# A change to a kernel

A Trainium2 kernel in raw Bass. Each change is traced through the code before it is run; then its result is given, and at the end why.

## The inputs

From the reference program:

~~~python
D_MODEL = 1024
BATCH = 1
SEQ = 512
DEPTH = 1
CHUNK = 64
N_MEM = 256
MIX_WIDTH = D_MODEL
M_WIDTH = MIX_WIDTH // 2
M_HEADS = 4
M_HDIM = M_WIDTH // M_HEADS
M_CONV = 4
F_BIAS_LO = 3.0
F_BIAS_HI = 6.0
R_WIDTH = MIX_WIDTH - M_WIDTH
R_HDIM = 64
R_HEADS = R_WIDTH // R_HDIM
R_DECAY_LORA = 64
R_AAA_LORA = 64
R_GATE_LORA = 160
DECAY_SCALE = math.exp(-0.5)
X_HEADS = 4
X_HDIM = D_MODEL // X_HEADS
D_FF = 2816
FFN_CONV = 3
NORM_EPS = 1e-6
GN_EPS = 64e-5
M_COLS = 4 * M_WIDTH + 2 * M_HEADS
R_COLS = 3 * R_WIDTH + R_DECAY_LORA + R_AAA_LORA + R_GATE_LORA
IN_COLS = M_COLS + R_COLS
MEM_LEN = 256
ROPE_THETA = 500000.0
EPS = 1e-6
NEG = -1e30
Q_BLOCK = 128
N_BRANCH = 3
BRANCH_WIDTH = 512
A_HEADS = 8
A_HEAD_DIM = 64
A_ROT = A_HEAD_DIM // 4
IDX_HEADS = 8
IDX_DIM = 64
IDX_ROT = IDX_DIM // 4
TOPK_MAX = 256
B_HEADS = 8
B_NOPE = 64
B_ROPE = 32
B_VDIM = 64
B_QK = B_NOPE + B_ROPE
B_Q_RANK = 384
B_KV_RANK = 256
M_HEAD_DIM = 128
_drawn_inputs = setup_inputs
def setup_inputs(seed=0):
    out = dict(first_inputs(seed))
    for name, value in second_inputs(seed + 1).items():
        if name != "x":
            out[name + "_2"] = value
    return out
def setup_inputs(seed=0):
    import zlib
    import numpy as np
    out = dict(_drawn_inputs(seed))
    spreads = {}
    factors = {'norm_mix': 2.811,
     'm_conv_b': 7.819,
     'm_norm_g': 6.73,
     'r_a0': 3.293,
     'r_kk': 8.0,
     'r_gn_g': 7.506,
     'r_gn_b': 6.72,
     'norm_x': 8.0,
     'norm_mem': 8.0,
     'norm_ffn': 3.866,
     'f_conv_b': 5.644,
     'norm_final': 2.756,
     'g_norm_2': 7.951,
     'g_qn_a_2': 8.0,
     'g_kn_a_2': 8.0,
     'g_cq_2': 8.0,
     'g_ckv_2': 8.0,
     'g_qn_b_2': 8.0,
     'g_kn_b_2': 8.0,
     'g_mem_2': 8.0,
     'g_qn_m_2': 8.0,
     'g_kn_m_2': 8.0}
    for name, (base, spread) in spreads.items():
        noise = np.random.default_rng([zlib.crc32(name.encode()), seed]).standard_normal(out[name].shape)
        drawn = base * np.exp(spread * noise) if base else spread * noise
        out[name] = __import__('jax').numpy.asarray(drawn.astype(out[name].dtype))
    for name, factor in factors.items():
        out[name] = (out[name] * factor).astype(out[name].dtype)
    return out
~~~

## The kernel

This version passes the check below. Parts that the changes do not touch are left out, as marked.

~~~python
import math
from collections import namedtuple
from contextlib import ExitStack, contextmanager
import numpy as np
import concourse.bass as bass
from concourse import mybir
F32 = mybir.dt.float32
F32R = mybir.dt.float32r
I32 = mybir.dt.int32
ALU = mybir.AluOpType
ACT = mybir.ActivationFunctionType
AX = mybir.AxisListType.X
P = 128
S = 512
D = 1024
DT = D // P
# ... lines 17 to 20 left out
NEG = -1e30
# ... lines 22 to 31 left out
XH, XHD = 4, 256
# ... lines 33 to 36 left out
AH, AHD, AROT = 8, 64, 16
# ... lines 38 to 52 left out
def padded(blocks, before=0):
# ... lines 54 to 96 left out
            plan.append(("branch", feature_tile("w_branch_2", m * P, P, BW, n * BW)))
# ... lines 98 to 213 left out
    def ge(self, n):
        return self.sem, self.base + n
    def all(self):
        return self.sem, self.base + self.total
class Kernel:
# ... lines 219 to 233 stand in the diff
    def sbuf(self, ctx, name, shape, dt=F32, high=False, streamed=False):
        size = -(-math.prod(shape[1:]) * 4 // 32) * 32
        phase = self.placed["parts"] if streamed else 0
        step = ROW if streamed else 32
        def begin(hole):
            return hole[1] - size - (hole[1] - size - phase) % step if high else hole[0] + (phase - hole[0]) % step
        fits = [(i, hole) for i, hole in enumerate(self.holes) if hole[0] <= begin(hole) <= hole[1] - size]
        i, hole = fits[-1 if high else 0]
        start = begin(hole)
        self.holes[i:i + 1] = [rest for rest in ((hole[0], start), (start + size, hole[1])) if rest[0] < rest[1]]
        ctx.callback(self.release, start, start + size)
        self.placed[name] = start
        return self.nc.alloc_sbuf_tensor_at(name, shape, dt, offset=start)
    def over(self, name, shape, dt, other, offset=0):
        return self.nc.alloc_sbuf_tensor_at(name, shape, dt, offset=self.placed[other] + offset)
    def release(self, start, end):
        holes = []
        for hole in sorted(self.holes + [(start, end)]):
# ... lines 252 to 333 left out
def feature_major(x, ktiles=DT, n=S):
    def emit(k, pe, t0, bank, arriving=None):
        for kt in range(ktiles):
            t = t0 + kt // 8
            if kt % 8 == 0:
                pe.wait_ge(*k.tile_ready(t))
            if arriving:
                pe.wait_ge(*arriving.ready(kt))
            hi, lo = k.slot(t)
            cols = slice((kt % 8) * P, (kt % 8 + 1) * P)
            last = product(k, bank[:, 0:n], Halves(hi[:, cols], lo[:, cols]), x[:, kt, 0:n], kt == 0, kt == ktiles - 1)
            if kt % 8 == 7 or kt == ktiles - 1:
                last.then_inc(k.tile_used, 1)
    return emit
# ... lines 348 to 354 stand in the diff
        count[job.engine] += 1
# ... lines 356 to 362 stand in the diff
                before(sp)
            k.prefetch(sp, k.used)
            if after:
                after(sp)
        @block.tensor
        def _(pe):
            if arriving:
                arriving.pe(pe)
            for i, (job, (t0, t1)) in enumerate(zip(jobs, slots)):
                assert all(k.plan[t][0] == job.name for t in range(t0, t1))
                if beside and i == beside_at[1]:
                    pe.wait_ge(*taken[jobs[beside.nt - 1].engine].ge(nth[beside.nt - 1]))
                    beside.pe_sums(pe)
                if beside and i == beside_at[2]:
                    if i > 4:
                        pe.wait_ge(*taken[jobs[4].engine].ge(nth[4]))
                    beside.pe_turns(pe)
                if i == 1 and arriving:
# ... lines 381 to 386 stand in the diff
            for i, (job, (t0, t1)) in enumerate(zip(jobs, slots)):
                if name == "act":
                    if beside and i in beside_at:
                        (beside.act_squares, beside.act_roots, beside.act_parts)[beside_at.index(i)](eng)
                    k.split_high(eng, t1 + LEAD)
                if job.engine == name:
                    eng.wait_ge(k.tile_used, t1)
                    job.take(eng, chain, k.banks[i % banks]).then_inc(*taken[name].inc())
                for j in ([i - 1] if i else []) + ([i] if i == len(jobs) - 1 else []):
                    if name == "act" and jobs[j].then:
                        eng.wait_ge(*taken[jobs[j].engine].ge(nth[j]))
                        jobs[j].then(eng)
        @block.scalar
        def _(act):
            if arriving:
# ... lines 402 to 408 left out
        def _(dve):
# ... lines 410 to 412 left out
            if beside:
                beside.dve(dve)
        @block.gpsimd
        def _(pool):
            if arriving:
                if slots[0][0]:
                    k.split_low(pool, slots[0][0] + LEAD)
                arriving.pool(pool)
            if beside:
                k.split_low(pool, slots[beside_at[0]][0] + LEAD)
                beside.pool_squares(pool)
                k.split_low(pool, slots[beside_at[2]][0] + LEAD)
                beside.pool_parts(pool)
            k.split_low(pool, k.used + LEAD)
class Background:
# ... lines 428 to 434 stand in the diff
        return (i - self.alone) % 6 if i >= self.alone else 6 + i % 2
    def pe(self, pe, steps):
        k = self.k
        for at in range(self.pe_at, min(self.pe_at + steps, DT * len(self.jobs))):
            i, kt = divmod(at, DT)
            t = self.tile(i)
            if kt == 0:
                assert k.plan[t][0] == self.jobs[i][0]
                pe.wait_ge(*k.tile_ready(t))
# ... lines 444 to 449 stand in the diff
            self.pe_at = at + 1
            if kt == DT - 1:
                last.then_inc(k.tile_used, 1)
                k.used += 1
    def tile(self, i):
        return self.first + i + (self.hole[1] if i >= self.hole[0] else 0)
    def take(self, act, i):
        act.wait_ge(self.k.tile_used, self.tile(i) + 1)
        self.k.nc.scalar.copy(self.jobs[i][1], self.k.banks[self.bank(i)]).then_inc(self.k.background_taken, 1)
    def act(self, act, steps):
        for at in range(self.act_at, min(self.act_at + steps, DT * len(self.jobs))):
            i, kt = divmod(at, DT)
            if kt == 0:
                if i:
# ... lines 464 to 473 stand in the diff
            @block.scalar
            def _(act):
                self.act(act, max(0, gating.tiles * DT + 1 - self.act_at))
                act.wait_ge(k.background_taken, self.taken + gating.tiles)
                gating.act_gated(act)
                if tables:
                    self.act(act, DT)
                    tables.act(act)
# ... lines 482 to 484 left out
            def _(dve):
                gating.dve(dve)
                if tables:
                    tables.dve(dve)
# ... lines 489 to 496 left out
class Idle:
    def pe(self, pe, steps):
        pass
    def act(self, act, steps):
        pass
def project_tokens(k, name, x, tokens, take, ktiles=DT, width=512, before=None):
# ... lines 503 to 506 left out
    out_taken = k.counter("bank_taken_act")
# ... lines 508 to 534 left out
class Norms:
# ... lines 536 to 543 left out
        self.tiles = [(g, first, last) + tile for g, (size, members) in enumerate(groups)
                      for first, last, tile in [(m == 0, m == len(members) - 1, t) for m, t in enumerate(members)]]
# ... lines 546 to 569 left out
        self.tiles = [tile[:4] + (dst[:, i, :],) + tile[5:] for i, tile in enumerate(self.tiles)]
# ... lines 571 to 575 left out
    def all_ready(self, pe):
        for i in range(max(0, len(self.tiles) - 2), len(self.tiles)):
            pe.wait_ge(*self.ready(i))
    def act(self, act, beside=None):
# ... lines 580 to 584 left out
    def act_squares(self, act, beside=None, begin=0, end=MAX_ROWS):
        k, nc, G, n, nt, per, tiles = self.k, self.k.nc, self.named, self.n, self.nt, self.per, self.tiles
# ... lines 587 to 600 left out
        k, nc, G, n, nt, per, tiles = self.k, self.k.nc, self.named, self.n, self.nt, self.per, self.tiles
# ... lines 602 to 606 left out
        k, nc, G, n, nt, per, tiles = self.k, self.k.nc, self.named, self.n, self.nt, self.per, self.tiles
# ... lines 608 to 617 left out
        k, nc, G, n, nt, per, tiles = self.k, self.k.nc, self.named, self.n, self.nt, self.per, self.tiles
# ... lines 619 to 630 left out
        k, nc, G, n, nt, per, tiles = self.k, self.k.nc, self.named, self.n, self.nt, self.per, self.tiles
# ... lines 632 to 640 left out
        k, nc, G, n, nt, per, tiles = self.k, self.k.nc, self.named, self.n, self.nt, self.per, self.tiles
# ... lines 642 to 652 left out
        k, nc, G, n, nt, per, tiles = self.k, self.k.nc, self.named, self.n, self.nt, self.per, self.tiles
# ... lines 654 to 686 left out
        k, nc, G, n, nt, per, tiles = self.k, self.k.nc, self.named, self.n, self.nt, self.per, self.tiles
# ... lines 688 to 696 left out
    def dve(self, dve, beside=None):
# ... lines 698 to 703 left out
        k, nc, G, n, nt, per, tiles = self.k, self.k.nc, self.named, self.n, self.nt, self.per, self.tiles
# ... lines 705 to 721 left out
        k, nc, G, n, nt, per, tiles = self.k, self.k.nc, self.named, self.n, self.nt, self.per, self.tiles
# ... lines 723 to 746 left out
        k, nc, G, n, nt, per, tiles = self.k, self.k.nc, self.named, self.n, self.nt, self.per, self.tiles
# ... lines 748 to 806 left out
class Gating:
    def __init__(self, k, y, z, sg, dst, tiles):
        self.k, self.y, self.z, self.sg, self.dst, self.tiles = k, y, z, sg, dst, tiles
    def act_gated(self, act):
        G = self.k.counter
        for t in range(self.tiles):
            self.k.nc.scalar.activation(self.z[:, t, :], self.z[:, t, :], ACT.Silu).then_inc(*G("silu_ready").inc())
# ... lines 814 to 819 stand in the diff
            self.k.nc.scalar.activation(self.sg[:, m, :], self.sg[:, m, :], ACT.Sigmoid).then_inc(*G("gate_ready").inc())
    def dve(self, dve):
        for t in range(self.tiles):
            dve.wait_ge(*self.k.counter("silu_ready").ge(t + 1))
            self.k.nc.vector.tensor_tensor(self.z[:, t, :], self.y[:, t, :], self.z[:, t, :],
                                           ALU.mult).then_inc(*self.k.counter("gated_ready").inc())
        for t in range(self.tiles):
            dve.wait_ge(*self.k.counter("high_made").ge(t + 1))
            self.k.nc.vector.tensor_tensor(self.dst.lo[:, t, :], self.z[:, t, :], self.dst.hi[:, t, :].bitcast(F32),
                                           ALU.subtract).then_inc(*self.k.counter("low_made").inc())
class Splitting:
    def __init__(self, k, src, dst, tiles):
        self.k, self.src, self.dst, self.tiles = k, src, dst, tiles
    def ready(self, t):
        return self.k.counter("low_made").ge(t + 1)
    def all_ready(self, pe):
        pe.wait_ge(*self.ready(self.tiles - 1))
# ... lines 837 to 841 left out
    def dve(self, dve):
        for t in range(self.tiles):
            dve.wait_ge(*self.k.counter("high_made").ge(t + 1))
            self.k.nc.vector.tensor_tensor(self.dst.lo[:, t, :], self.src[:, t, :], self.dst.hi[:, t, :].bitcast(F32),
                                           ALU.subtract).then_inc(*self.k.counter("low_made").inc())
# ... lines 847 to 849 left out
    def __init__(self, name, x, bank, engine, take, n=S, ktiles=DT):
        self.name, self.x, self.engine, self.do_take, self.n, self.ktiles = name, x, engine, take, n, ktiles
        self.tiles, self.banks = -(-ktiles // 8), [bank]
# ... lines 853 to 861 left out
    def __init__(self, name, x, tokens, banks, dst, ktiles=DT, width=512):
        self.name, self.x, self.banks, self.dst, self.ktiles, self.width = name, x, banks, dst, ktiles, width
        self.engine, self.nt, self.per = "act", tokens // P, SLOT // width
        self.tiles = ktiles // self.per
# ... lines 866 to 877 left out
class Fill:
    def __init__(self, k, jobs, arriving=None, first=None, early=None):
        self.k, self.jobs, self.arriving, self.at_pe, self.at_act = k, jobs, early or arriving, 0, 0
# ... lines 881 to 888 left out
    def taken(self, j):
        return self.counters[self.jobs[j].engine].ge(sum(job.engine == self.jobs[j].engine for job in self.jobs[:j + 1]))
    def pe(self, pe, steps):
        k = self.k
        for j, i in self.plan[self.at_pe:self.at_pe + steps]:
            job = self.jobs[j]
            t, ends = self.first[j] + job.steps[i][0], job.steps[i][1]
            if i == 0:
                before = {self.jobs[b].engine: b for b in range(j) if set(self.jobs[b].banks) & set(job.banks)}
                for b in before.values():
                    pe.wait_ge(*self.taken(b))
# ... lines 900 to 903 left out
            if j == 0 and self.arriving:
                pe.wait_ge(*self.arriving.ready(i))
# ... lines 906 to 939 left out
        tiles = [k.x[:, i, :] for i in range(4)] + [q[:, i, :] for q in qk for i in range(2)] + [k.y[:, i, :] for i in (6, 7)]
# ... lines 941 to 991 left out
def mlstm(k, h_in, arriving, early, qk, v, o, rkv, wa, gd, lora, lora_g, pairs, rooms, core, raw, norm):
# ... lines 993 to 1012 left out
    jobs = []
    for i, name in enumerate(names):
        bank = FILLS[i % 2]
# ... lines 1016 to 1092 left out
    def norm_functions(act, h, step):
        if step == 0:
# ... lines 1095 to 1098 left out
            nc.scalar.activation(rs, k.banks[DEN], ACT.Square, scale=math.sqrt(EPS)).then_inc(*G("den_ready").inc())
# ... lines 1100 to 1119 left out
    def norm_end(dve, chain, h):
        chain(nc.vector.scalar_tensor_tensor(out=hm[:], in0=hm[:], scalar=k.vec("m_norm_g", h), in1=rs, op0=ALU.mult, op1=ALU.mult))
        dve.wait_ge(*fill.taken(names.index(f"o{h}")))
        nc.vector.tensor_tensor(y[:, h, :], hm[:], o[:, h, :], ALU.mult).then_inc(*normed.inc())
    def weigh(dve, chain, n):
        h, j = divmod(n, ST)
        ed = e[:, n % 4, 0:width[j]]
        dve.wait_ge(*expd.ge(n + 1))
        dve.wait_ge(*sent.ge(n + 1))
        chain(nc.vector.scalar_tensor_tensor(out=ed, in0=k.banks[SCORE[n % 2]][:, 0:width[j]], scalar=MHD ** -0.5, in1=ed,
                                             op0=ALU.mult, op1=ALU.mult))
        nc.vector.tensor_tensor(e[:, n % 4, 0:P], e[:, n % 4, 0:P], k.const("key_le_query"), ALU.mult).then_inc(*prob.inc())
# ... lines 1132 to 1140 left out
    with k.stage() as block:
# ... lines 1142 to 1155 left out
        def _(pe):
# ... lines 1157 to 1168 left out
            pe.wait_ge(*fill.taken(VALUES))
# ... lines 1170 to 1382 left out
def shifted(k, dve, chain, bank, dst, mu, tile, rows=P, at=0):
# ... lines 1384 to 1502 left out
        self.units = [b.rearrange("p (e u t) -> p e u t", e=2, u=ST) for b in k.banks]
# ... lines 1504 to 1516 left out
def rwkv_core(k, pairs, lanes, step_T, gain, gd, lora_g, rkv, norm):
# ... lines 1518 to 1581 left out
        for bank, left, right in ((lane.new, lane.invT, lane.tmp), (lane.newT, lane.tmp, lane.invT)):
# ... lines 1583 to 1653 left out
    def dve_masks(dve, g, nth, step):
# ... lines 1655 to 1657 left out
        if step < 2:
            dve.wait_ge(*C("product_ready").ge(3 * g + step + 1))
            for e in range(2):
                dst = (lane.lbk, lane.mbk)[step]
                nc.vector.tensor_tensor(dst[:, e], lane.units[lane.banks(g).products[step][e]],
                                        over(k.const(("before", "upto")[step]), 2, ST), ALU.mult).then_inc(*C("masked_ready").inc())
# ... lines 1664 to 1712 left out
        bank = k.banks[gate_bank[p]]
# ... lines 1714 to 1808 left out
def rwkv_outputs(k, ctx, state, step_T, gain, rkv, decay, norm):
    nc, G = k.nc, k.counter
    half = [slice(0, CH), slice(CH, P)]
    bank = [b[:, 0:PAIRS * CH].rearrange("p (q v) -> p q v", q=PAIRS) for b in k.banks]
# ... lines 1813 to 1832 left out
    with k.stage() as block:
        @block.sync
        def _(sp):
# ... lines 1836 to 1839 left out
            sp.wait_ge(k.small_landed, k.small)
# ... lines 1841 to 1866 left out
        def _(act):
# ... lines 1868 to 1872 left out
            for p in range(PAIRS):
                fill.act(act, 4)
                act.wait_ge(*G("sums_ready").ge(PAIRS + p + 1))
                nc.scalar.activation(square[p], k.banks[p], ACT.Sqrt, bias=k.vec("gn_eps"), scale=1.0 / RHD).then_inc(*G("root_ready").inc())
# ... lines 1877 to 1907 left out
def add_to_x(k, name, x, ktiles=DT, tiles=1, arriving=None, before=None, after=None):
    nc = k.nc
    project(k, [Job(name, feature_major(x, ktiles), "dve", lambda e, c, b, m=m: nc.vector.tensor_tensor(
        k.x[:, m, :], k.x[:, m, :], b, ALU.add), tiles) for m in range(DT)], arriving, before, after)
class Unit:
    def __init__(self, pairs, keys, value, width, out, row=0, mask=None, scale=None):
# ... lines 1914 to 1920 stand in the diff
    turned, copied, summed, taken = G("turned_ready"), G("turned_taken"), G("sum_ready"), G("out_taken")
    NS, NB = 4, 3
    TURN, SUM = 3, 4
    with ExitStack() as ctx:
# ... lines 1925 to 1933 stand in the diff
                        if i >= NB:
                            pe.wait_ge(*expd.ge(i - NB + 1))
# ... lines 1936 to 1939 left out
                        background.pe(pe, pace)
# ... lines 1941 to 1948 left out
                    if 0 <= i - SUM and (i - SUM) % ST == ST - 1:
                        m, h, un = i - SUM, (i - SUM) // ST, units[i - SUM]
                        pe.wait_ge(*copied.ge(m + 1))
                        if h:
                            pe.wait_ge(*taken.ge(h))
# ... lines 1954 to 1961 left out
            def _(dve):
                chain = Chain(dve, G("dve_step"))
                for i in range(n + 1):
                    if i < n:
# ... lines 1966 to 1977 left out
                        else:
                            chain(nc.vector.tensor_reduce(st[:, 0:1], src, AX, ALU.max))
                            nc.vector.tensor_scalar(st[:, 1:2], st[:, 0:1], -scale, None, ALU.mult).then_inc(*maxed.inc())
# ... lines 1981 to 1988 left out
            def _(act):
                for i in range(n + SUM):
                    if i < n:
# ... lines 1992 to 1996 left out
                        nc.scalar.activation(s[:, i % NS, 0:un.keys], src, ACT.Exp, bias=small[:, i % NS, 1:2],
                                             scale=1.0 if un.mask is not None else scale,
                                             accum_out=small[:, i % NS, 2:3]).then_inc(*expd.inc())
# ... lines 2000 to 2008 left out
                    if 0 <= i - SUM and (i - SUM) % ST == ST - 1:
# ... lines 2010 to 2012 left out
                        nc.scalar.copy(un.out, k.banks[5][rows, :] if len(un.value) == 1 else
                                       k.psum[:, 5:7, :]).then_inc(*taken.inc())
# ... lines 2015 to 2023 left out
def attend_pairs(k, units, values, outs, background):
# ... lines 2025 to 2027 left out
    turned, copied, summed, taken = G("turned_ready"), G("turned_taken"), G("sum_ready"), G("out_taken")
    NS, NB, STEPS = 2 * ST, 3, 2
    TURN, SUM, OUT = 3, 4, 5
    with ExitStack() as ctx:
        s = k.sbuf(ctx, k.fresh("scores"), [P, 2, P * ST * (ST + 1) // 2])
        pT = k.sbuf(ctx, k.fresh("probT"), [P, 2, ST, S])
        small = k.sbuf(ctx, k.fresh("row_stats"), [P, NS, 4])
# ... lines 2035 to 2039 left out
        with k.stage() as block:
            @block.tensor
            def _(pe):
                for j in range(n + SUM):
# ... lines 2044 to 2051 left out
                    if sums_pair(j):
                        p = (j - SUM) // ST
                        pe.wait_ge(*copied.ge(2 * (j - SUM) + 2))
                        if p:
                            pe.wait_ge(*taken.ge(p))
# ... lines 2057 to 2073 left out
            def _(dve):
                chain = Chain(dve, G("dve_step"))
                for j in range(n + 1):
                    if j < n:
                        un = units[j]
                        dve.wait_ge(*scored.ge(j + 1))
                        for e, (q, key, scale) in enumerate(un.heads):
# ... lines 2081 to 2083 left out
                            nc.vector.tensor_tensor_reduce(out=scores(j, e), in0=k.banks[u % NB][:, 0:un.keys], in1=un.mask,
                                                           scale=scale, scalar=-2 * NEG, op0=ALU.add, op1=ALU.min,
                                                           accum_out=small[:, u % NS, 1:2]).then_inc(*maxed.inc())
# ... lines 2087 to 2095 left out
            def _(act):
                for j in range(n + SUM):
                    if j < n:
                        un = units[j]
                        for e in range(2):
                            u = 2 * j + e
                            act.wait_ge(*maxed.ge(u + 1))
                            nc.scalar.activation(scores(j, e), scores(j, e), ACT.Exp, bias=small[:, u % NS, 1:2],
                                                 scale=-1.0, accum_out=small[:, u % NS, 2:3]).then_inc(*expd.inc())
                    background.act(act, 1)
                    if sums_pair(j):
                        p = (j - SUM) // ST
                        act.wait_ge(*summed.ge(p + 1))
                        nc.scalar.copy(outs[p], k.banks[OUT]).then_inc(*taken.inc())
# ... lines 2110 to 2125 left out
class LateNorm:
    def __init__(self, k, h, gain, root, squares, total, bank):
        self.k, self.h, self.gain, self.root, self.squares, self.total, self.bank = k, h, gain, root, squares, total, bank
    def act_tile(self, act, m, free=None):
# ... lines 2130 to 2132 left out
        if m == 0 and free:
            act.wait_ge(*free)
# ... lines 2135 to 2137 left out
    def act_root(self, act):
        k, G = self.k, self.k.counter
        act.wait_ge(*G("summed").ge(1))
        k.nc.scalar.activation(self.root, k.banks[self.bank], ACT.Sqrt, bias=k.vec("eps"), scale=1.0 / D).then_inc(*G("rooted").inc())
# ... lines 2142 to 2158 left out
def queries(k, ctx, yh, h, q):
# ... lines 2160 to 2168 left out
    def bank(job):
        return k.banks[job % BANKS]
    def freed(pe, job):
        if job - BANKS >= DT:
            pe.wait_ge(*G("value_taken").ge(job - BANKS - DT + 1))
        elif job >= BANKS:
            pe.wait_ge(*G("added").ge(job - BANKS + 1))
    with k.stage() as block:
# ... lines 2177 to 2192 left out
        def _(dve):
# ... lines 2194 to 2200 left out
            for t in range(DT):
                dve.wait_ge(k.tile_used, first + t + 1)
                nc.vector.tensor_tensor(q[:, t, :], bank(DT + t), late.root, ALU.mult).then_inc(*G("value_taken").inc())
# ... lines 2204 to 2216 left out
def memory_attention(k, x_ctx, y_ctx):
    nc = k.nc
    with ExitStack() as ctx:
        h = halves(k, ctx, k.fresh("h"), [P, DT, S], high=True)
        o_ctx = ctx.enter_context(ExitStack())
        key, value = k.x_key, k.x_value
        with ExitStack() as q_ctx:
            q = k.sbuf(q_ctx, "x_query", [P, DT, S])
            queries(k, y_ctx, halves(k, y_ctx, "y_parts", [P, DT, S]), h, q)
            y_ctx.close()
            o = k.sbuf(o_ctx, "x_out", [P, DT, S])
            units = []
            for head in range(XH):
                for t in range(ST):
                    tok = slice(t * P, (t + 1) * P)
# ... lines 2232 to 2238 stand in the diff
    mem = halves(k, ctx, k.fresh("memory_normed"), [P, DT, MEM])
    return mem, Norms(k, ctx, [(D, [(raw[:, t, :], mem[:, t, :], P, k.vec(gain, t)) for t in range(DT)])], MEM,
                      landed=lambda i: k.small_load(), tag="memory_", sum_bank=sum_bank, turn_bank=turn_bank)
def conv_glu(k, h, o, o_ctx):
    oh = halves(k, o_ctx, "x_out_parts", [P, DT, S])
    o_ctx.close()
    with ExitStack() as ctx:
        with ExitStack() as act_ctx:
# ... lines 2247 to 2257 left out
def add_and_glu(k, o, oh, h, act_t, gate, raw, root, start):
# ... lines 2259 to 2272 left out
    def bank(job):
        return k.banks[job % BANKS]
# ... lines 2275 to 2277 left out
    def taken_before(pe, job):
# ... lines 2279 to 2281 left out
        elif job == 0:
            pe.wait_ge(*G("value_taken").ge(FT - 2))
        elif job == LATER - 3:
            pe.wait_ge(*G("value_taken").ge(FT - 1))
        elif job == LATER - 2:
            pe.wait_ge(*G("value_taken").ge(FT))
    def freed(pe, job):
        if DT <= job - BANKS:
            f, half = divmod(job - BANKS - DT, 2)
            pe.wait_ge(*(G("value_taken") if half else G("gate_taken")).ge(f + 1))
        elif job >= BANKS:
            pe.wait_ge(*G("added").ge(job - BANKS + 1))
    def times_value(dve, f):
# ... lines 2295 to 2299 left out
        nc.vector.tensor_tensor(g, bank(gate_job(f) + 1), g, ALU.mult).then_inc(*G("value_taken").inc())
    with k.stage() as block:
# ... lines 2302 to 2387 left out
        def high(act, f):
            act.wait_ge(*G("value_taken").ge(f + 1))
            nc.scalar.copy(act_t.hi[:, f, :], gate[:, f % GATES, :]).then_inc(*G("act_high").inc())
        @block.scalar
        def _(act):
# ... lines 2393 to 2396 left out
                late.act_tile(act, m, G("low_made").ge(DT))
# ... lines 2398 to 2423 left out
            small = start.y[:, 2, :]
# ... lines 2425 to 2451 left out
        self.count, self.before = count, before
    def ge(self, n):
        return self.count.ge(self.before + n)
# ... lines 2455 to 2499 left out
        self.ctx, self.h_ctx, self.branch, self.at, self.index = (ExitStack() for _ in range(5))
# ... lines 2501 to 2511 left out
class SecondNorm:
# ... lines 2513 to 2518 left out
    def act_tile(self, act, m):
# ... lines 2520 to 2525 left out
        nc.scalar.activation(self.squares[1] if m else self.totals[1], k.x[:, m, :], ACT.Square,
                             scale=k.vec("norm_final", m)).then_inc(*G("squared").inc())
# ... lines 2528 to 2541 left out
        for total, bank in zip(self.totals, banks):
            k.nc.tensor.matmul(k.banks[bank], k.const("ones"), total, start=True, stop=True).then_inc(*G("summed").inc())
    def act_first_root(self, act, bank):
        k, G = self.k, self.k.counter
        act.wait_ge(*G("summed").ge(2))
        k.nc.scalar.activation(self.root, k.banks[bank], ACT.Sqrt, bias=k.vec("eps"), scale=1.0 / D).then_inc(*G("rooted").inc())
    def act_second_root(self, act):
        k, G = self.k, self.k.counter
        act.wait_ge(*G("mean_ready").ge(1))
        k.nc.scalar.activation(self.step, self.step, ACT.Sqrt, bias=k.vec("eps"), scale=1.0 / D).then_inc(*G("rooted").inc())
# ... lines 2552 to 2592 left out
def select_keys(k, qk, qi, ki, wi, wiT, v, chosen, cos, sin, y, sg, gained_matrix, q_scale, background, fill):
    nc, G = k.nc, k.counter
    norms_ctx = ExitStack()
    with norms_ctx, ExitStack() as ctx:
# ... lines 2597 to 2639 left out
        def act_dots(act, t):
            keys = (t + 1) * P
            for h in range(AH):
# ... lines 2643 to 2646 left out
                nc.scalar.activation(r[:, i % 3, 0:keys], k.banks[i % DOTS][:, 0:keys], ACT.Relu,
                                     scale=AHD ** -0.5).then_inc(*G("relu_ready").inc())
# ... lines 2649 to 2768 left out
def close_branch(k, n, y, z, sg, merged, background, before=None):
    nc = k.nc
    def weigh(m):
        def take(dve, chain, bank):
            dve.wait_ge(*k.counter("gate_ready").ge(m + 1))
            chain(nc.vector.tensor_tensor(sg[:, m, :], bank, sg[:, m, :], ALU.mult))
            return nc.vector.tensor_tensor(merged[:, m, :], merged[:, m, :], sg[:, m, :], ALU.add)
        return take
    with ExitStack() as ctx:
# ... lines 2778 to 2785 stand in the diff
        self.key = k.sbuf(self.at, "b_k", [P, BH, S], high=True)
        self.c = self.key[:, 0:5, :]
# ... lines 2788 to 2795 left out
class LatentTables:
    def __init__(self, k, latent, room):
        self.k, self.latent = k, latent
        self.rope = RopeTables(k, None, "freq_b", latent.cos[:], latent.sin[:], room, room[:, 2, :].bitcast(I32),
                               landed=(k.small_landed, k.small + 16))
# ... lines 2801 to 2818 left out
def close_sparse(k, y, z, sg, merged, background, latent):
    nc, G = k.nc, k.counter
    c, ch, key, v, q = latent.c, latent.ch, latent.key, latent.v, k.x
    yh = Halves(*(k.over(f"a_gated_{part}", [P, 4, S], F32R, "x", i * 4 * S * 4) for i, part in enumerate(("hi", "lo"))))
    gating = Gating(k, y, z, sg, yh, 4)
# ... lines 2824 to 2837 left out
    def bank(job):
        return k.banks[job % BANKS]
# ... lines 2840 to 2861 left out
    with k.stage() as block:
# ... lines 2863 to 2866 left out
        def _(pe):
# ... lines 2868 to 2887 left out
            for pair in range(BH // 2):
# ... lines 2889 to 2892 left out
                if pair < BH // 2 - 1:
                    last.then_inc(*G("score_ready").inc())
# ... lines 2895 to 2899 left out
            for t in range(ST):
# ... lines 2901 to 2905 left out
                if t < ST - 1:
                    last.then_inc(*G("score_ready").inc())
# ... lines 2908 to 2918 left out
        def _(act):
# ... lines 2920 to 2927 left out
            def root(n):
                act.wait_ge(*G("summed").ge(n + 1))
                nc.scalar.activation(roots[n], k.banks[SUMS[n]], ACT.Sqrt, bias=k.vec("eps"),
                                     scale=1.0 / (P * group.count(n))).then_inc(*G("rooted").inc())
# ... lines 2932 to 2960 left out
            for pair in range(BH // 2):
                if pair < BH // 2 - 1:
                    act.wait_ge(*G("score_ready").ge(pair + 1))
# ... lines 2964 to 2971 left out
            for t in range(ST):
                if t < ST - 1:
                    act.wait_ge(*G("score_ready").ge(BH // 2 - 1 + t + 1))
# ... lines 2975 to 2981 left out
        def _(dve):
# ... lines 2983 to 2986 left out
            def weigh(m):
                dve.wait_ge(*G("gate_ready").ge(m + 1))
                dve.wait_ge(k.tile_used, first + m + 1)
                nc.vector.tensor_tensor(merged[:, m, :], bank(m), sg[:, m, :], ALU.mult).then_inc(*G("bank_taken_dve").inc())
# ... lines 2991 to 3133 left out
def latent_branch(k, merged, latent):
    nc = k.nc
    with ExitStack() as ctx:
# ... lines 3137 to 3152 left out
        close_branch(k, 1, y, z, sg, merged, background, before=lambda sp: k.load_small(sp, k.memory_rows, k.mem2T))
def close_memory(k, y, z, sg, merged, background):
    nc, G = k.nc, k.counter
    with ExitStack() as ctx:
        yh = halves(k, ctx, k.fresh("gated"), [P, 4, S])
        gating = Gating(k, y, z, sg, yh, 4)
        background.finish(gating)
        mh = k.h
# ... lines 3161 to 3167 stand in the diff
                for m in range(DT):
                    sp.wait_ge(*G("added").ge(m + 1))
                    sp.dma_start(k.out[:, m, :], k.x[:, m, :]).then_inc(k.stored, 16)
# ... lines 3171 to 3177 stand in the diff
                    if begin == 0:
                        pe.wait_ge(*k.tile_ready(out_first + m))
# ... lines 3180 to 3185 left out
                        last = product(k, k.banks[m], Halves(hi[:, cols], lo[:, cols]), mh[:, kt, :], kt == 0, kt == DT - 1)
                    if end == DT:
                        last.then_inc(k.tile_used, 1)
            @block.scalar
            def _(act):
                gating.act_gates(act)
                for m in range(DT):
                    k.split_high(act, first + m + 1 + LEAD)
                    act.wait_ge(*G("merged_ready").ge(m + 1))
                    nc.scalar.copy(mh.hi[:, m, :], merged[:, m, :]).then_inc(*G("merged_high").inc())
                k.split_high(act, k.used)
# ... lines 3197 to 3227 left out
    background = gates(k, "m2_z", z, sg)
# ... lines 3229 to 3359 left out
def build(nc, weights, vectors, constants, xT, memT, mem2T, lora, positions, out, plan, const_at, n_vec):
    with ExitStack() as ctx:
# ... lines 3362 to 3368 left out
        psum = ctx.enter_context(nc.psum_tensor("banks", [P, 8, 512], F32))
        k.psum = psum
        k.banks = [psum[:, b, :] for b in range(8)]
        k.landed = [ctx.enter_context(nc.semaphore(f"slot{i}_landed")) for i in range(SLOTS)]
        k.high_ready = ctx.enter_context(nc.semaphore("high_ready"))
        k.low_ready = ctx.enter_context(nc.semaphore("low_ready"))
        k.spilled = ctx.enter_context(nc.semaphore("spilled"))
        k.x_spill = nc.dram_tensor("x_spill", (P, DT, S), F32, kind="Internal").ap()
        k.xT, k.split_h, k.split_l, k.used_before, k.split_at_end = xT, 0, 0, 0, 0
        k.tile_used = ctx.enter_context(nc.semaphore("tile_used"))
        x_landed = [ctx.enter_context(nc.semaphore(f"x_half{i}_landed")) for i in range(2)]
        tables_landed = ctx.enter_context(nc.semaphore("tables_landed"))
        k.background_taken, k.taken_in_background = ctx.enter_context(nc.semaphore("background_taken")), 0
        k.small_landed = ctx.enter_context(nc.semaphore("small_landed"))
        k.stored = ctx.enter_context(nc.semaphore("out_stored"))
# ... lines 3384 to 3392 left out
        def load_tables(sp):
            sp.dma_start(k.consts[:, 2 * P:], constants[:, 2 * P:]).then_inc(tables_landed, 16)
# ... lines 3395 to 3401 stand in the diff
        start = memory_attention(k, x_ctx, y_ctx)
    second_block(k, start)
# ... lines 3404 to 3436 left out
~~~

## The check

Each version is built for the chip and then run in the instruction-level simulator with its race detector on. The run must end, and the outputs must be finite and agree with the reference within bounds. A version can fail by a data race, a semaphore race, a deadlock, NaN or inf, wrong values, a read of memory that it has not written, or a refusal by the build. The simulator fills memory that was never written with NaN and refuses most reads of bytes that still belong to an earlier tile.

## Change 1, to the kernel above

~~~diff
--- before.py
+++ after.py
@@ -219,15 +219,17 @@
     def __init__(self, nc, ctx):
         self.nc, self.ctx, self.counters, self.names = nc, ctx, {}, 0
         self.holes = [(-(-nc.sbuf_base // 32) * 32, nc.sbuf_top // 32 * 32)]
-        self.small, self.placed = 0, {}
+        self.small, self.placed, self.region = 0, {}, ExitStack()
     def counter(self, name):
         if name not in self.counters:
             self.counters[name] = Counter(self.ctx.enter_context(self.nc.semaphore(name)))
         return self.counters[name]
     @contextmanager
-    def stage(self):
-        with self.nc.Block() as block:
-            yield block
+    def stage(self, joined=False):
+        if not joined:
+            self.region.close()
+            self.block = self.region.enter_context(self.nc.Block())
+        yield self.block
         for s in self.counters.values():
             s.base += s.total
             s.total = 0
@@ -348,7 +350,7 @@
 class Job:
     def __init__(self, name, emit, engine, take, tiles=1, then=None):
         self.name, self.emit, self.engine, self.take, self.tiles, self.then = name, emit, engine, take, tiles, then
-def project(k, jobs, arriving=None, before=None, after=None, banks=8, beside=None, beside_at=None, first_act=None):
+def project(k, jobs, arriving=None, before=None, after=None, banks=8, beside=None, beside_at=None, first_act=None, free=None):
     taken = {"act": k.counter("bank_taken_act"), "dve": k.counter("bank_taken_dve")}
     count, nth, slots = {"act": 0, "dve": 0}, [], []
     for job in jobs:
@@ -356,7 +358,7 @@
         nth.append(count[job.engine])
         slots.append((k.used, k.used + job.tiles))
         k.used += job.tiles
-    with k.stage() as block:
+    with k.stage(joined=bool(free)) as block:
         @block.sync
         def _(sp):
             if before:
@@ -381,6 +383,8 @@
                     arriving.all_ready(pe)
                 if i >= banks:
                     pe.wait_ge(*taken[jobs[i - banks].engine].ge(nth[i - banks]))
+                elif free:
+                    free(pe, i)
                 job.emit(k, pe, t0, k.banks[i % banks], None if i else arriving)
         def take_out(eng, name):
             chain = Chain(eng, k.counter(f"{name}_step"))
@@ -428,7 +432,7 @@
     def __init__(self, k, jobs):
         self.k, self.jobs, self.first = k, jobs, k.used
         self.pe_at = self.act_at = 0
-        self.alone, self.hole = len(jobs), (len(jobs), 0)
+        self.alone, self.hole, self.joined = len(jobs), (len(jobs), 0), False
         self.taken = k.taken_in_background
         k.taken_in_background += len(jobs)
     def bank(self, i):
@@ -444,6 +448,8 @@
                 before = [j for j in range(i) if self.bank(j) == self.bank(i)]
                 if before:
                     pe.wait_ge(k.background_taken, self.taken + before[-1] + 1)
+                elif self.joined and self.bank(i) == 5:
+                    pe.wait_ge(*k.counter("out_taken").ge(0))
             hi, lo = k.slot(t)
             cols = slice(kt * P, (kt + 1) * P)
             last = product(k, k.banks[self.bank(i)], Halves(hi[:, cols], lo[:, cols]), k.h[:, kt, :], kt == 0, kt == DT - 1)
@@ -464,10 +470,16 @@
                     self.take(act, i - 1)
                 self.k.split_high(act, self.tile(i) + 1 + LEAD)
             self.act_at = at + 1
+    def left(self, pe, bank):
+        jobs = [i for i in range(len(self.jobs)) if self.bank(i) == bank]
+        if jobs:
+            pe.wait_ge(self.k.background_taken, self.taken + jobs[-1] + 1)
+        else:
+            pe.wait_ge(*self.k.counter("out_taken").ge(0))
     def finish(self, gating, tables=None):
         k, rest = self.k, DT * len(self.jobs)
-        self.alone = -(-self.pe_at // DT)
-        with k.stage() as block:
+        self.alone, self.joined = -(-self.pe_at // DT), not tables
+        with k.stage(joined=self.joined) as block:
             @block.tensor
             def _(pe):
                 self.pe(pe, rest)
@@ -814,6 +826,8 @@
         for t in range(self.tiles):
             act.wait_ge(*G("gated_ready").ge(t + 1))
             self.k.nc.scalar.copy(self.dst.hi[:, t, :], self.z[:, t, :]).then_inc(*G("high_made").inc())
+    def all_ready(self, pe):
+        pe.wait_ge(*self.k.counter("low_made").ge(0))
     def act_gates(self, act):
         G = self.k.counter
         for m in range(DT):
@@ -1914,7 +1928,7 @@
         self.scale = scale
         self.pairs, self.keys, self.value, self.width, self.out, self.row, self.mask = (
             pairs, keys, value, width, out, row, mask)
-def attend(k, units, scale, background=Idle(), pace=0):
+def attend(k, units, scale, background=Idle(), pace=0, free=None):
     nc, G = k.nc, k.counter
     n = len(units)
     scored, maxed, expd, scaled = G("score_ready"), G("max_ready"), G("exp_ready"), G("prob_ready")
@@ -1925,9 +1939,11 @@
         s = k.sbuf(ctx, k.fresh("scores"), [P, NS, S])
         pT = k.sbuf(ctx, k.fresh("probT"), [P, 2, max(un.keys for un in units) // P, S])
         small = k.sbuf(ctx, k.fresh("row_stats"), [P, NS, 4])
-        with k.stage() as block:
+        with k.stage(joined=bool(free)) as block:
             @block.tensor
             def _(pe):
+                if free:
+                    pe.wait_ge(*free)
                 for i in range(n + SUM):
                     if i < n:
                         un = units[i]
@@ -2232,7 +2248,7 @@
                     units.append(Unit([(q[:, 2 * head + j, tok], key[:, 2 * head + j, :]) for j in range(2)], MEM,
                                       [lambda c, head=head, j=j: value[:, c, (2 * head + j) * P:(2 * head + j + 1) * P] for j in range(2)],
                                       P, o[:, 2 * head:2 * head + 2, :]))
-            attend(k, units, XHD ** -0.5)
+            attend(k, units, XHD ** -0.5, free=k.counter("value_taken").ge(0))
         x_ctx.close()
         return conv_glu(k, h, o, o_ctx)
 def normed_memory(k, ctx, raw, gain, sum_bank=0, turn_bank=4):
@@ -2778,8 +2794,15 @@
         yh = halves(k, ctx, k.fresh("gated"), [P, 4, S])
         gating = Gating(k, y, z, sg, yh, 4)
         background.finish(gating)
-        project(k, [Job("branch", feature_major(yh, 4), "dve", weigh(m)) for m in range(DT)], before=before,
-                first_act=gating.act_gates)
+        def load(sp):
+            sp.wait_ge(*k.counter("score_ready").ge(0))
+            before(sp)
+        def free(pe, i):
+            if i == 0:
+                gating.all_ready(pe)
+            background.left(pe, i)
+        project(k, [Job("branch", feature_major(yh, 4), "dve", weigh(m)) for m in range(DT)], before=load,
+                first_act=gating.act_gates, free=free)
 class Latent:
     def __init__(self, k):
         self.at, self.c_ctx, self.key_ctx = ExitStack(), ExitStack(), ExitStack()
@@ -3161,7 +3184,7 @@
         first, out_first = k.used, k.used + DT
         k.used = out_first + DT
         assert [k.plan[t][0] for t in range(first, k.used)] == ["branch"] * DT + ["w_out_2"] * DT
-        with k.stage() as block:
+        with k.stage(joined=True) as block:
             @block.sync
             def _(sp):
                 k.prefetch(sp, k.used)
@@ -3171,7 +3194,9 @@
                 sp.wait_ge(k.stored, 16 * DT)
             @block.tensor
             def _(pe):
+                gating.all_ready(pe)
                 for m in range(DT):
+                    background.left(pe, m)
                     feature_major(yh, 4)(k, pe, first + m, k.banks[m])
                 parts = [(m, 0, DT - 2) for m in range(3)] + [(m, DT - 2, DT) for m in range(3)] + [(m, 0, DT) for m in range(3, DT)]
                 for m, begin, end in parts:
@@ -3395,7 +3420,8 @@
         k.x_spilled = [(sem, 32) for sem in x_landed]
         k.load_inputs, k.load_tables, k.tables_landed = load_inputs, load_tables, (tables_landed, 48)
         k.inputs_landed = lambda i: (tables_landed, 32) if i is None else (x_landed[i * 2 // DT], 16)
-        stages(k)
+        with k.region:
+            stages(k)
 def stages(k):
     with ExitStack() as x_ctx, ExitStack() as y_ctx:
         mixer(k, x_ctx, y_ctx)
~~~

### Trace

1. The hunks in order.
- `Kernel.__init__`/`stage`: an `ExitStack` named `region` holds one open Block. A stage with `joined=True` adds to it, and otherwise the old Block closes first. Counter bases still advance after each stage.
- `project`: new `free`, which joins the stage and is called for jobs with `i < banks`.
- `Background`: new `joined`, a bank 5 wait on `out_taken`, and `left(pe, bank)`. `finish` joins when `tables` is absent.
- `Gating.all_ready`: PE waits for `low_made`.
- `attend`: new `free`, a PE wait. `memory_attention` passes `value_taken`.
- `close_branch`: `load` waits on `score_ready`, and `free` waits on gating and the banks.
- `close_memory`: joined stage with `all_ready` and `left` on PE.
- `build`: `stages(k)` runs inside `k.region`.

2. Are the `ge(0)` values right? `ge(n)` returns `self.base + n`. When a stage ends, `s.base += s.total`. If queries adds 8 to `value_taken` on base b, the base becomes b+8. `free=k.counter("value_taken").ge(0)` is evaluated next and gives b+8, the full count. `out_taken`, `low_made` and `score_ready` work the same way, because later joined stages that do not increment them leave the base alone. This assumes that the decorated bodies run when they are defined. The printed lines do not decide that, nor whether a Block accepts a second body for an engine.

3. Attend joined to queries. `scores`, `probT` and `row_stats` may land on bytes of `y_parts`, freed by `y_ctx.close()`. PE waits for all eight `value_taken`. The DVE multiply that increments it first waits `k.tile_used, first + t + 1`, so PE has finished reading its operands. That multiply also reads `late.root`, so the root activation is over. DVE's first write in attend follows `scored`, which follows the PE wait. The q tiles are written by that same multiply. This join holds.

4. PSUM from attend into `finish`. Score banks 0 to 2 are read before the transposes of the probabilities, and the transposed banks are copied before the sums (`pe.wait_ge(*copied.ge(m + 1))`). Both come before PE's last sums. Bank 5 may still be under ACT's `nc.scalar.copy(un.out, k.banks[5]...)`. With `alone` = 4, job 9 has bank (9-4)%6 = 5 and no earlier job there, so the new `elif` waits for `out_taken`. Jobs 4 to 8 use banks 0 to 4. Jobs before `alone` stay on 6 and 7. Closed by the bank 5 wait.

5. PSUM from `finish` into the branch products. With 12 jobs (four z tiles, eight sg tiles) and `alone` = 4, banks 0 and 1 last hold jobs 10 and 11, banks 2 to 5 jobs 6 to 9, and banks 6 and 7 jobs 2 and 3. `left` waits `self.taken + jobs[-1] + 1` for each. With `alone` = 12, banks 0 to 5 have no job and `out_taken` covers attend. Each case has its wait.

6. `yh`, on bytes freed by attend. ACT writes `dst.hi` after `gated_ready`, behind its own output copy, which waited `summed`. PE's reads of `probT` are therefore over. DVE writes `dst.lo` after `high_made`. PE reads both after `low_made`. In `close_memory`, ACT overwrites `k.h.hi` only after `merged_ready`, which depends on branch products issued after the background's matmuls. The Trainium skill states that MATMULs start and complete in program order, so those reads are finished.

7. What else did the removed Block end order on ACT? In `finish`, ACT copies background results into z and sg through `take`: `nc.scalar.copy(self.jobs[i][1], ...).then_inc(k.background_taken, 1)`. In the next stage ACT runs `act_gates`: `for m in range(DT):` followed directly by `activation(self.sg[:, m, :], self.sg[:, m, :], ACT.Sigmoid)`. Source lines 817 to 820 are fully shown in the printed kernel, so there is no wait inside that loop. In `close_memory` the scalar body begins with `gating.act_gates(act)`.

8. Does some wait on ACT cover those copies? For z there is `act.wait_ge(k.background_taken, self.taken + gating.tiles)`, value taken+4, before `act_gated`. It is a same-engine wait placed exactly between copy and in-place read. For sg the value taken+12 would be needed. Early sg copies are partly covered: PE waits `background_taken` to reuse a bank and ACT waits `tile_used` on that product. The last is not: `act` takes job i-1 at the start of job i, so job 11 is taken after the loop, in left-out lines 482 to 484. Those three lines must also hold the rest of `act` and the vector decorator, so little room for another wait remains, although this is inferred.

9. Trip by hand, last sg tile. `take(11)` waits `tile_used`, then copies bank 1 into sg[:, 7, :] and raises `background_taken` to taken+12. Sigmoids m = 0 to 6 follow with no wait, then m = 7 reads sg[:, 7, :]. The new waits on taken+12 are all on PE, through `left`. The skill warns that FIFO order does not make same-engine read-after-write safe: it measured a stale ScalarE accumulator output used as the next op's `scale`. It also says an intervening op removed the DVE case, so the chip might read correctly. A race detector that demands a semaphore would still report the pair. The z wait and the DVE `Chain` suggest that such edges are demanded.

10. `load` on SP waits for `score_ready`, which covers PE's reads of queries and keys. Where `memory_rows` lies is left out. `k.prefetch`, `split_low` and the pool body of `finish` are left out too. No added compute operand is illegal, and space does not grow.

11. Forecast. The PSUM and `yh` handovers have explicit waits. The weakest point is sg: ACT's last background copy and ACT's in-place Sigmoid were separated by the Block boundary and now have no semaphore between them in the printed lines. It occurs on every schedule, first in the latent branch's close if its left-out scalar lines add nothing, otherwise in `close_memory`. The likely report is a data race. What remains open is whether a same-engine pair several instructions apart is flagged.

Verdict before the run: it fails with a data race (chance of passing: 42 in 100).

### Result

The version failed with a data race.

~~~text
RaceCondition: Single-core race (core 0)
READ(b_gate_12848) without proper synchronization with prior op WRITE(b_gate_12848) which is Activation instruction #872, but this READ is only synchronized with Activation instructions through #871.
Prior Instruction I-13952 : ACT TensorCopy wait:S[tile_used]>=200 out=[dt.float32@b_gate_12848_set+2048:[[4096, 128], [1, 512]]] in=[dt.float32@banks_set+512:[[4096, 128], [1, 512]]]  update:S[background_taken]++1
Current Instruction I-14151 : ACT Activation out=[dt.float32@b_gate_12848_set+2048:[[4096, 128], [1, 512]]] in=[dt.float32@b_gate_12848_set+2048:[[4096, 128], [1, 512]], 0, 1, 0] func=ActivationFunctionType.Sigmoid  update:S[gate_ready]++1
~~~

## Trying a fix

Steps 7 to 9 found this. Offset 2048 is tile 4 of `b_gate`, job 8, not job 11: its copy from bank 1 is instruction #872, while the Sigmoid is ordered only through #871. A wait in `act_gates` for all of the background's copies serves both callers.

~~~diff
--- before.py
+++ after.py
@@ -480,4 +480,5 @@
         k, rest = self.k, DT * len(self.jobs)
         self.alone, self.joined = -(-self.pe_at // DT), not tables
+        gating.filled = k.background_taken, self.taken + len(self.jobs)
         with k.stage(joined=self.joined) as block:
             @block.tensor
@@ -820,4 +821,5 @@
     def __init__(self, k, y, z, sg, dst, tiles):
         self.k, self.y, self.z, self.sg, self.dst, self.tiles = k, y, z, sg, dst, tiles
+        self.filled = None
     def act_gated(self, act):
         G = self.k.counter
@@ -831,4 +833,6 @@
     def act_gates(self, act):
         G = self.k.counter
+        if self.filled:
+            act.wait_ge(*self.filled)
         for m in range(DT):
             self.k.nc.scalar.activation(self.sg[:, m, :], self.sg[:, m, :], ACT.Sigmoid).then_inc(*G("gate_ready").inc())
~~~

The wait counts every copy into `sg`, and ACT issues all of those copies before `act_gates`, so it orders each Sigmoid after its copy and cannot deadlock if the count is right. The count is the one that `left` uses for a last job. No space is added. The remaining risk is a second pair that the removed Block boundaries had ordered, such as a reuse of `yh` or `memory_rows`, which this report could have hidden. Chance of passing: 77 in 100.

The patched version passed the check.

The pass confirms that a wait on ACT for its own background copies removes the reported race and deadlocks nowhere; the patched version was not run on a chip. The patch cures the fault. It asks for the last copy before the first Sigmoid, so it gives up their overlap; a wait per tile inside the loop of `act_gates` would need less. "Both callers" counts printed callers only, and that ACT issues every copy before `act_gates` rests on left-out lines.

## Why change 1 failed

The deciding rule comes from the message: same-engine order on ACT does not count as synchronisation between a write and a later read of the same bytes. Before change 1 the Block boundary between `finish` and the branch stage ordered the copies into `sg` before the in-place Sigmoids.

Chip harm is unclear. The Trainium skill says that queue order does not make a same-engine read-after-write safe, but that one intervening op removed the measured DVE case. Here at least three copies and four Sigmoids likely lie between the reported pair.

The trace in hindsight. Step 7 decided it, by finding no wait between the copies and the in-place Sigmoid; steps 8 and 9 gave the needed `background_taken` values. Step 9's trip follows m = 7 with `alone` = 4. The reported pair is m = 4, and job 8 on bank 1 fits (8 - `alone`) % 6 = 1, so `alone` was 1 or 7. Step 8's remark on three left-out lines and step 6's placement of `yh` were guesses, and step 2 assumed when the bodies run. The result settles step 11's doubt: the checker does flag a same-engine pair several instructions apart. The patched version passed, so no second fault that the check can see was hidden behind this one.

To carry over. When two Blocks are merged into one, list for each engine the bytes that it reads in the second and that any engine, itself included, wrote in the first, the bytes that it writes in the second and that any engine, itself included, used in the first, and in PSUM every bank and quadrant that it touches in the second and that another engine touched in the first. For each, PE's matmuls against its own earlier matmuls apart (they complete in program order, though different row tiles in one bank still need a wait or an explicit drain), find a semaphore wait on that engine, or for its own earlier compute a wait or an explicit drain, before the access, that orders it after the earlier one, directly or through another engine. A wait on PE for bank reuse orders ACT with its own copy only if ACT then waits for something that PE does after that wait.
